# A change to a kernel

A Trainium2 kernel in raw Bass. Each change is traced through the code before it is run; then its result is given, and at the end why.

## The inputs

From the reference program:

~~~python
D_MODEL = 1024
BATCH = 1
SEQ = 512
DEPTH = 2
N_HEADS = 16
N_KV_HEADS = 2
HEAD_DIM = 64
GROUP = N_HEADS // N_KV_HEADS
ROT_DIM = HEAD_DIM // 4
ROPE_THETA = 500000.0
WINDOW = 128
BLOCK = 128
CONV_CH = D_MODEL // 2
CONV_WIDTH = 31
D_FF = -(-(8 * D_MODEL) // (3 * 256)) * 256
EPS = 1e-6
Q_W = N_HEADS * HEAD_DIM
KV_W = N_KV_HEADS * HEAD_DIM
IN_W = Q_W + 2 * KV_W + 2 * CONV_CH + 2 * D_MODEL
SPLITS = tuple(int(s) for s in np.cumsum([Q_W, KV_W, KV_W, CONV_CH, CONV_CH, D_MODEL])[:])
DEPTH_2 = 1
CHUNK = 128
RET_HEADS = 4
RET_DK = 128
RET_DV = 256
RET_QK_W = RET_HEADS * RET_DK
RET_V_W = RET_HEADS * RET_DV
SGU_GROUPS = 4
SGU_W = 1024
SGU_GW = SGU_W // SGU_GROUPS
D_FF_2 = 2816
CONV_W = 3
ROPE_BASE = 10000.0
IN_SPLITS = (RET_QK_W, RET_QK_W, RET_V_W, RET_V_W, SGU_W, SGU_W, D_MODEL, D_MODEL)
IN_W_2 = sum(IN_SPLITS)
_drawn_inputs = setup_inputs
def setup_inputs(seed=0):
    out = dict(first_inputs(seed))
    for name, value in second_inputs(seed + 1).items():
        if name != "x":
            out[name + "_2"] = value
    return out
def setup_inputs(seed=0):
    import zlib
    import numpy as np
    out = dict(_drawn_inputs(seed))
    spreads = {}
    factors = {'norm_mix': 3.009,
     'q_norm': 8.0,
     'k_norm': 8.0,
     'sinks': 18.089,
     'conv_ln_g': 3.41,
     'conv_ln_b': 3.681,
     'sgu_ln_b_2': 20.338,
     'b_spatial_2': 19.359,
     'conv_b_2': 4.06,
     'sgu_ln_g_2': 5.611,
     'g_post_mix_2': 3.79,
     'g_pre_ffn_2': 3.029,
     'g_post_ffn_2': 4.334}
    for name, (base, spread) in spreads.items():
        noise = np.random.default_rng([zlib.crc32(name.encode()), seed]).standard_normal(out[name].shape)
        drawn = base * np.exp(spread * noise) if base else spread * noise
        out[name] = __import__('jax').numpy.asarray(drawn.astype(out[name].dtype))
    for name, factor in factors.items():
        out[name] = (out[name] * factor).astype(out[name].dtype)
    return out
~~~

## The kernel

This version passes the check below. Parts that the changes do not touch are left out, as marked.

~~~python
# ... lines 1 to 4 stand in the diff
ALU = mybir.AluOpType
ACT = mybir.ActivationFunctionType
F32 = mybir.dt.float32
F32R = mybir.dt.float32r
P = 128
D = 1024
T = 512
KT = D // P
TB = T // P
DEPTH = 2
HEADS, KV_HEADS, HD = 16, 2, 64
QT = HEADS * HD // P
CONV_CH, TAPS = 512, 31
CT = CONV_CH // P
PADW = T + 32
FF = 2816
FT = FF // P
EPS = 1e-6
ROT = HD // 4
RH, DK, DV = 4, 128, 256
SGU_G = 4
# ... lines 26 to 32 stand in the diff
assert sum(map(sum, TAPS_U)) + sum(TAPS_KV) + sum(map(sum, TAPS_Q)) + sum(TAPS_B) == CT * TAPS
WARM = 6
TABLES_DURING = {0: (1, 2), 1: (3,)}
# ... lines 36 to 49 stand in the diff
C_N = 384
A_QN, A_KN, A_SINK, A_CW, A_CB, A_LG, A_LB, A_GF, A_GN = 0, 1, 2, 18, 142, 146, 150, 154, 162
A_N = 170
B_G0, B_GP, B_GF, B_GO, B_DL, B_CV = 0, 8, 16, 24, 32, 40
B_N = B_CV + 8 * FT
class Loops:
# ... lines 56 to 60 left out
        if sem.name not in self.counts:
# ... lines 62 to 64 left out
    def loop(self, start, end):
        key = (self.name, self.n_loops)
        self.n_loops += 1
        strides = self.strides.setdefault(key, {})
        with self.eng.Fori(start, end) as i:
            outer = {k: (c.base, c.n) for k, c in self.counts.items()}
            for k, c in self.counts.items():
                if strides.get(k, 0):
                    c.base, c.n = self.eng.snap(c.base + c.n + (i - start) * strides[k]), 0
            before = {k: c.n for k, c in self.counts.items()}
            yield i
            for k, c in self.counts.items():
                strides[k] = c.n - before.get(k, 0)
        for k, c in self.counts.items():
            base, n = outer.get(k, (0, 0))
            c.base, c.n = base, n + (end - start) * strides[k]
class Count:
    def __init__(self, eng, sem):
        self.eng, self.sem, self.base, self.n = eng, sem, 0, 0
    def up(self, by=1):
        self.n += by
        return by
    def skip(self, by=1):
        self.n += by
    def next(self, by=1):
        self.n += by
        return self.base + self.n
    def now(self, back=0):
        return self.base + (self.n - back)
def program(nc, W, X, CONST, PARL, PARS, ROPE1, ROPE2, SGT, DIST, GOUT, OUT, strides):
    with ExitStack() as ctx:
# ... lines 96 to 103 left out
        raw = sb("w_raw", [P, 2, CH])
        whi = sb("w_hi", [P, 2, CH], F32R)
        wlo = sb("w_lo", [P, 2, CH], F32R)
# ... lines 107 to 110 left out
        parl = sb("parl", [P, A_N])
        pars = sb("pars", [P, B_N])
        rstd = sb("rstd", [P, T])
# ... lines 114 to 116 left out
        tA = sb("tA", [P, T + 2])
        tB = sb("tB", [P, T + 2])
        tC = sb("tC", [P, T])
        tD = sb("tD", [P, T])
# ... lines 121 to 132 left out
        xh = sb("in_hi", [P, KT, T], F32R)
        (xf,) = phase(("in_sum", [P, KT, T], F32))
        xl = sb("in_lo", [P, KT, T], F32R)
        _, _, w3 = phase(("act_hi__", [P, FT, T], F32), ("act__", [P, FT - 2, T], F32), ("w_third_sum", [P, 2, CH // 4], F32))
        acth, actl = phase(("act_hi", [P, FT, T], F32R), ("act_lo", [P, FT, T], F32R))
        _, actf = phase(("act_hi_", [P, FT, T], F32R), ("act", [P, FT, T], F32))
        early = [P, 3, KT // 2, T // 2]
        erh, erl = phase(("early_hi", early, F32R), ("early_lo", early, F32R))
        _, erf = phase(("early_hi_", early, F32R), ("early", early, F32))
        (ga, y, apad, qr, _, kd, _, va, _, pr, pt, _, rope1) = phase(
            ("gate_a", [P, KT, T], F32), ("conv_y", [P, CT, T], F32), ("conv_in", [P, CT, PADW], F32),
            ("q", [P, 2, T], F32), ("q_pad", [P, 2, T], F32), ("k", [P, 2, T], F32),
            ("k_pad", [P, 2, T], F32), ("v", [P, TB, 2, 128], F32), ("v_pad", [P, TB, 4, 128], F32),
            ("probs", [P, 2, 4, 256], F32), ("probs_turned", [P, 2, 896], F32), ("probs_pad", [P, 2, 896], F32),
            ("rope1", [P, 2, T], F32))
        _, _, cvh, _, gb2, gb4, gb3, mh, ml, cvl, gb67, gb01, gb5 = phase(
# ... lines 149 to 154 left out
        (us, sv, _, _, gtab, btab, st, _, bsp, wspr) = phase(
            ("u_gelu", [P, KT, T], F32), ("sv", [P, TB, D], F32), ("sv_pad", [P, TB, D], F32),
            ("sv_pad_", [P, TB, D], F32), ("sgu_g", [P, D], F32), ("sgu_b", [P, D], F32),
            ("bn", [P, TB, 2, 6], F32), ("sgu_pad", [P, 2 * D - TB * 2 * 6], F32),
            ("sgu_bias", [P, SGU_G, P], F32), ("w_sp", [P, SGU_G, P], F32))
        _, _, _, yh, yl = phase(
# ... lines 161 to 168 left out
        _, _, dist = phase(("msgu_d", [P, KT, T], F32), ("og_d", [P, KT // 2, T], F32), ("dist", [P, 2, DWIN], F32))
        _, _, ogh, ogl, ar = phase(
# ... lines 171 to 175 left out
        mm = [psum("mm0", [P, T]), psum("mm1", [P, T])]
        sp = [psum("sp0", [P, 4, 256]), psum("sp1", [P, 4, 256])]
        spf = [t[:, :, :].rearrange("p a b -> p (a b)") for t in sp]
# ... lines 179 to 194 left out
        s_whi = sem("w_hi_ready")
        s_w = sem("w_ready")
        s_mm = sem("tile_ready")
        s_half = sem("half_done")
        s_mmf = sem("tile_taken")
# ... lines 200 to 202 left out
        s_val = sem("vector_value")
# ... lines 204 to 207 left out
        s_sq = sem("square_ready")
        s_sum = sem("square_added")
# ... lines 210 to 237 left out
        s_do = sem("vector_own")
# ... lines 239 to 254 left out
        s_so = sem("weight_operand_ready")
        s_ds = sem("weight_sum_by_vector")
# ... lines 257 to 259 left out
        s_sm = sem("strassen_product_ready")
        s_sc = sem("product_copied")
        s_sv = sem("product_taken")
        s_cv = sem("kept_act_ready")
# ... lines 264 to 268 left out
        TH = T // 2
        gout = sq[:, :, :].rearrange("p a t -> p (a t)")
        up_banks = [(mm[0][:], mm[1][:]), (spf[0][:, 0:T], spf[0][:, T:2 * T])]
        four = (*up_banks[0], *up_banks[1])
# ... lines 273 to 277 left out
        two = onr[:, 1, 0:P:HD].bitcast(F32)
        ems, kt, kr, ks = (ga[:, k, :] for k in range(4, KT))
        LEAD = TAPS - 1
        def tile(t, m, lo=0, hi=T):
            if isinstance(m, int):
                return t[:, m, lo:hi]
            return t[:, bass.ds(m, 1), lo:hi].rearrange("p a t -> p (a t)")
        def col(t, c):
            return t[:, c:c + 1] if isinstance(c, int) else t[:, bass.ds(c, 1)]
# ... lines 287 to 289 left out
        OP = CH // 4
        quarters = tuple(slice(i * OP, (i + 1) * OP) for i in range(4))
        parts = tuple(slice(i * OP // 2, (i + 1) * OP // 2) for i in range(2))
        A12, A22, A21, A11 = (slice(i * OP, (i + 1) * OP) for i in range(4))
        T1, T2, B21, B11, T3, T4, B22 = range(7)
        first_half, second_half = slice(0, TH), slice(TH, T)
# ... lines 296 to 301 left out
        def spot(t, n):
            return t[:, n // 4, n % 4 * OP:n % 4 * OP + OP]
# ... lines 304 to 309 left out
        bank_x = [four[0][:, 0:TH], four[1][:, 0:TH]]
        bank_y = [spf[a][:, 0:TH] for a in range(2)]
        bank_z = [spf[a][:, T:T + TH] for a in range(2)]
        banks_yz = [sp[a][:, 0:4:2, :] for a in range(2)]
        copies_12 = [tD[:], sq[:, 0, :]]
# ... lines 315 to 320 stand in the diff
            L = Loops(e, "sp", strides)
            w_free, raw_q, k_in, k_turned = (L.count(s) for s in (s_w, s_qr, s_kr, s_kt))
            operands = L.count(s_so)
            def load_free(n, slot, read, cols=CH):
                e.wait_ge(s_so, read)
                e.dma_start(raw[:, slot, 0:cols],
                            W[bass.ds(n, 1), :, 0:cols].rearrange("a p c -> (a p) c")).then_inc(s_raw[slot], 16)
            def swap_pairs(dst, src):
                for to, at in ((0, 1), (1, 0)):
                    e.dma_start(dst[to:P:PAIR, :], src[at:P:PAIR, :]).then_inc(s_sw, 16)
            def swap_halves(dst, src, told):
                for to, at in ((slice(0, DK // 2), slice(DK // 2, DK)), (slice(DK // 2, DK), slice(0, DK // 2))):
                    e.dma_start(dst[to, :], src[at, :]).then_inc(told, 16)
            def load(n, slot, cols=CH):
                e.wait_ge(s_w, w_free.next())
                e.dma_start(raw[:, slot, 0:cols],
                            W[bass.ds(n, 1), :, 0:cols].rearrange("a p c -> (a p) c")).then_inc(s_raw[slot], 16)
            def stage(n0, pairs, cols=(CH, CH)):
                with L.loop(0, pairs) as i:
                    for c in range(2):
                        load(n0 + i * 2 + c, c, cols[c])
            def first_weights(n, cs, landed):
                e.dma_start(raw[:, n, cs], W[n:n + 1, :, cs].rearrange("a p c -> (a p) c")).then_inc(landed, 16)
            def x_tiles(a, b, landed):
                e.dma_start(x[:, a:b, :], X[a:b].rearrange("k p t -> p k t")).then_inc(landed, 16)
# ... lines 346 to 364 left out
            with L.loop(0, DEPTH) as l:
# ... lines 366 to 394 left out
                def pair_weights(n_pair, slot, free, free_third):
                    e.wait_ge(s_so, free)
                    for cs, told in ((slice(2 * OP, CH), s_front[slot]), (slice(0, 2 * OP), s_raw[slot])):
                        e.dma_start(raw[:, slot, cs],
                                    W[bass.ds(n_pair, 1), :, cs].rearrange("a p c -> (a p) c")).then_inc(told, 16)
                    e.wait_ge(s_so, free_third)
                    e.dma_start(w3[:, slot, :], W[bass.ds(n_pair, 1), :, A21].rearrange("a p c -> (a p) c")).then_inc(s_w3[slot], 16)
                for slot in range(2):
                    e.dma_start(w3[:, slot, :],
                                W[bass.ds(n + (gate_up + slot), 1), :, A21].rearrange("a p c -> (a p) c")).then_inc(s_w3[slot], 16)
                pair_weights(n + (gate_up + 2), 0, operands.now(-5), operands.now(-6))
                pair_weights(n + (gate_up + 3), 1, operands.now(-12), operands.now(-13))
                operands.skip(16)
                with L.loop(0, L_GU // 2 - 2) as i:
# ... lines 409 to 421 stand in the diff
            sg = SGT[:, 2 * D:].rearrange("p (a g q) -> p a g q", a=2, g=SGU_G)
            for t, src in ((gtab, SGT[:, 0:D]), (btab, SGT[:, D:2 * D]), (bsp, sg[:, 0]), (wspr, sg[:, 1])):
                e.dma_start(t[:], src).then_inc(s_tab, 16)
            load(n + 2, 0)
            w_free.skip(1)
            load(n + 3, 1)
            stage(n + 4, (S_SV + S_U + S_SGU) // 2 - 2)
# ... lines 429 to 456 left out
        def _(e):
            L = Loops(e, "pool", strides)
            sq_in, added, zeroed = L.count(s_sq), L.count(s_sum), L.count(s_zs)
# ... lines 460 to 523 left out
        def _(e):
            L = Loops(e, "act", strides)
            whi_out, tiles, half, taken = L.count(s_whi), L.count(s_mm), L.count(s_half), L.count(s_mmf)
# ... lines 527 to 529 left out
            sqq, sq_out, added = L.count(s_sqq), L.count(s_sq), L.count(s_sum)
            scores, mxs, ex, turned, copied, gate = (L.count(s) for s in (s_s, s_m, s_e, s_pt, s_pc, s_ga))
            root, gel, par, r2 = L.count(s_rs), L.count(s_gel), L.count(s_par), L.count(s_r2)
            high, sums = L.count(s_sh), L.count(s_ds)
            done, copies = L.count(s_sm), L.count(s_sc)
# ... lines 535 to 542 left out
            def prep(slot, cols=CH, after_half=False):
                e.wait_ge(s_raw[slot], raws[slot].next(16))
                if after_half:
                    e.wait_ge(s_half, half.next())
                else:
                    e.wait_ge(s_mm, tiles.now())
                e.activation(whi[:, slot, 0:cols], raw[:, slot, 0:cols], ACT.Copy).then_inc(s_whi, whi_out.up())
# ... lines 550 to 553 left out
            def prep_part(slot, cs):
                e.activation(whi[:, slot, cs], raw[:, slot, cs], ACT.Copy).then_inc(s_whi, whi_out.up())
            def inverse_root(src, dst, signal=None):
                e.activation(src, src, ACT.Ln).then_inc(s_ao, own.up())
                e.wait_ge(s_ao, own.now())
                told = signal or fn
                e.activation(dst, src, ACT.Exp, scale=-0.5).then_inc(told.sem, told.up())
            def hi(dst, src, scale=1.0):
                e.activation(dst, src, ACT.Copy, scale=scale).then_inc(s_fn, fn.up())
            def square(src, k):
                e.activation(tile(sq, k), src, ACT.Square).then_inc(s_sq, sq_out.up())
# ... lines 565 to 656 left out
            for l in range(0, DEPTH):
# ... lines 658 to 760 left out
                def high_of(n, src):
                    e.activation(spot(whi, n), src, ACT.Copy).then_inc(s_sh, high.up())
# ... lines 763 to 765 left out
                def landed(slot):
                    e.wait_ge(s_raw[slot], raws[slot].next(16))
# ... lines 768 to 784 left out
                def squared(m, d):
                    e.wait_ge(s_sum, added.next())
                    square(x[:, m, :], d)
# ... lines 788 to 874 left out
                def silu():
                    e.wait_ge(s_val, val.next())
                    e.activation(tC[:], tA[:, 0:T], ACT.Silu).then_inc(s_fn, fn.up())
                def gated_pair(p, m, split):
                    last = p == FT - 1
                    e.wait_ge(s_ds, sums.next())
                    e.wait_ge(s_sm, done.now(1))
                    high_of(5, raw[:, p % 2, A12])
                    copied_out(copy_1[p % 2], bank_x[p % 2], 0)
                    if not last:
                        e.wait_ge(s_sm, done.now())
# ... lines 886 to 891 left out
                    if not last:
                        e.wait_ge(s_sm, done.now(-3))
                        first_and_second_high(p + 1)
                        e.wait_ge(s_sm, done.now(-4))
                        landed((p + 1) % 2)
                        other_highs(p + 1)
                        done.skip(7)
                    if split:
# ... lines 900 to 938 stand in the diff
            for i in range(2):
                prep(0, after_half=True)
                if i == 0:
                    e.wait_ge(s_msf, misc_taken.next())
                    inverse_root(tD[:], rstd[:], signal=root)
# ... lines 944 to 1151 left out
        def _(e):
# ... lines 1153 to 1184 left out
            def prep(slot, cols=CH, first=0):
                e.wait_ge(s_whi, whi_in.next())
                TT(wlo[:, slot, first:cols], raw[:, slot, first:cols], r32(whi[:, slot, first:cols]),
                   ALU.subtract).then_inc(s_w, w_out.up())
# ... lines 1189 to 1202 left out
            def lo(dst, src, hi_, out=None):
                e.wait_ge(s_fn, fn.next())
                told = out or sub
                TT(dst, src, r32(hi_), ALU.subtract).then_inc(told.sem, told.up())
            def in_lo(m, g):
                e.wait_ge(s_fn, fn.next())
                STT(tile(xl, m), tile(x, m), g, r32(tile(xh, m)), ALU.mult, ALU.subtract).then_inc(s_in, in_out.up())
            def last_square():
                e.wait_ge(s_sq, squares.next(KT))
                e.wait_ge(s_sum, added.next(KT - 1))
                TT(ssum[:], ssum[:], sq[:, (KT - 1) % 2, :], ALU.add).then_inc(s_sum, added.up())
            def prep_and_sum():
                e.wait_ge(s_whi, whi_in.next())
                for cs in (slice(0, CH // 2), slice(CH // 2, CH)):
                    TT(wlo[:, 1, cs], raw[:, 1, cs], r32(whi[:, 1, cs]), ALU.subtract).then_inc(s_w, w_out.up())
                    if cs.start == 0:
                        lo(ssr[:], ssum[:], sumh[:], rot)
# ... lines 1220 to 1277 left out
            for l in range(0, DEPTH):
# ... lines 1279 to 1485 left out
                def low_of(n, src):
                    e.wait_ge(s_sh, highs.next())
                    TT(spot(wlo, n), src, r32(spot(whi, n)), ALU.subtract).then_inc(s_so, operands.up())
# ... lines 1489 to 1650 left out
                for p in range(2, FT - 1):
                    gated_pair(p, p - 1, p > KEPT)
                gate_takes(FT - 2, 1)
                low_of(5, raw[:, 1, A12])
                silu = fn.next()
                low_of(4, w3[:, 1, :])
# ... lines 1657 to 1698 stand in the diff
                e.wait_ge(s_gel, gel.next())
                e.bn_stats(st[:, b, i, :], sv[:, b, i * T:i * T + T]).then_inc(s_do, own.up())
            for i in range(2):
                prep(0)
                if i == 0:
# ... lines 1704 to 1706 left out
                for b in range(TB):
                    e.wait_ge(s_mm, tiles.next())
                    TS(sv[:, b, i * T:i * T + T], four[wide_banks[b]], rt[:, b:b + 1], None, ALU.mult).then_inc(s_mmf, taken.up())
# ... lines 1710 to 1720 left out
            for c in range(S_U):
                step(TS(sv[:, c, :], sv[:, c, :], mv[:, c, 0:1], mv[:, c, 1:2], ALU.subtract, ALU.mult))
                step(TT(sv[:, c, :], sv[:, c, :], gtab[:], ALU.mult))
                TT(sv[:, c, :], sv[:, c, :], btab[:], ALU.add).then_inc(s_sub, sub.up())
# ... lines 1725 to 1912 left out
            first, second = halves
# ... lines 1914 to 2005 left out
        def _(e):
            L = Loops(e, "pe", strides)
            w_in, tiles, half, taken = L.count(s_w), L.count(s_mm), L.count(s_half), L.count(s_mmf)
            misc, misc_taken, inp, sub, rot = (L.count(s) for s in (s_ms, s_msf, s_in, s_sub, s_rot))
# ... lines 2010 to 2012 left out
            sums, k_turned, k_doubled = (L.count(s) for s in (s_hs, s_kt, s_kd))
            combos, operands, done = L.count(s_cmb), L.count(s_so), L.count(s_sm)
            copies, products, kept = L.count(s_sc), L.count(s_sv), L.count(s_cv)
# ... lines 2016 to 2020 left out
            def mm3(out, ah, al, bh, bl, first, last, **kw):
                if out.shape[-1] == 256:
                    out, bh, bl = (t[:, ::-1] for t in (out, bh, bl))
                MM(out, ah, bh, start=first, stop=False, **kw)
                MM(out, ah, bl, start=False, stop=False, **kw)
                return MM(out, al, bh, start=False, stop=last, **kw)
# ... lines 2027 to 2034 stand in the diff
                return ins
            def out_tile(bank, slot, at, hi_, lo_, n_k, ready=None):
                e.wait_ge(s_mmf, taken.next())
                product(bank, slot, at, hi_, lo_, range(n_k), ready).then_inc(s_mm, tiles.up())
            def small(lhs, rhs, src=None):
                if src is not None:
# ... lines 2041 to 2048 left out
            def tile_with_sum(bank, slot, at, n, low, j=0):
# ... lines 2050 to 2052 left out
                product(bank, slot, at + n, xh, xl, range(n, KT), first=False).then_inc(s_mm, tiles.up())
# ... lines 2054 to 2057 left out
            def first_pair():
                e.wait_ge(s_mmf, taken.next())
                for k in range(KT):
                    if k % HK == 0:
                        e.wait_ge(s_w, w_in.next())
# ... lines 2063 to 2069 left out
                e.wait_ge(s_w, w_in.next())
# ... lines 2071 to 2074 left out
                product(1, 1, KT - 1, xh, xl, range(KT - 1, KT), first=False).then_inc(s_mm, tiles.up())
                e.wait_ge(s_w, w_in.next())
                product(3, 1, KT, xh, xl, range(KT)).then_inc(s_mm, tiles.up())
# ... lines 2078 to 2080 left out
            def pair(hi_, lo_, ready=None, norm=False):
                for c in range(2):
                    e.wait_ge(s_w, w_in.next())
                    for d in range(2):
                        if norm and c == 0 and d == 1:
# ... lines 2086 to 2106 stand in the diff
                        e.wait_ge(s_cmb, combos.now(-ready(k)))
                    a = slice(k * P, k * P + P)
                    ins = mm3(out, spot(whi, n)[:, a], spot(wlo, n)[:, a], token_operand(HIGH, o, k),
                              token_operand(LOW, o, k), start and k == 0, k == HK - 1, skip_group_check=True)
                ins.then_inc(s_sm, done.up())
            def operand(n):
                e.wait_ge(s_so, operands.now(-n))
            def first_gated_pair():
# ... lines 2115 to 2120 left out
                e.wait_ge(s_sc, copies.now(-1))
# ... lines 2122 to 2125 left out
                e.wait_ge(s_sc, copies.now(-2))
                operand(6)
                times(bank_x[0], 4, T3, False, later(5))
                e.wait_ge(s_sc, copies.now(-3))
# ... lines 2130 to 2161 left out
            def gated_pair(p):
                a = p % 2
                last = p == FT - 1
# ... lines 2165 to 2299 left out
            def token_major(slot, bank, b, ready=None, free=taken):
                e.wait_ge(free.sem, free.next())
                ts = slice(b * P, (b + 1) * P)
                for k in range(KT):
                    if ready is not None:
                        e.wait_ge(ready.sem, ready.next())
# ... lines 2306 to 2309 left out
            def wide(slot, b, ready=None, parts=False):
                ts = slice(b * P, (b + 1) * P)
                for j in range(KT // 2):
                    k = slot * (KT // 2) + j
                    if parts and j % 2 == 0:
                        e.wait_ge(s_w, w_in.next())
                    if ready is not None:
                        e.wait_ge(ready.sem, ready.next())
                    ws = slice(T * j, T * j + T)
                    ins = mm3(four[wide_banks[b]], xh[:, k, ts], xl[:, k, ts], whi[:, slot, ws], wlo[:, slot, ws],
                              k == 0, k == KT - 1)
# ... lines 2321 to 2327 stand in the diff
            sum_halves(0, ssr[:])
            e.wait_ge(s_w, w_in.next(2))
            for b in range(TB):
                wide(1, b, None if b else inp).then_inc(s_mm, tiles.up())
                if b == 1:
                    e.wait_ge(s_rs, 1)
                    by_tokens(rstd)
            e.wait_ge(s_w, w_in.next())
# ... lines 2336 to 2338 left out
            ins.then_inc(s_half, half.up())
            e.wait_ge(s_w, w_in.next())
# ... lines 2341 to 2345 left out
            e.wait_ge(s_sub, sub.next(S_U))
# ... lines 2347 to 2421 left out
            first, second = halves
# ... lines 2423 to 2480 left out
            def turn_x(b):
# ... lines 2482 to 2486 left out
                for m in range(KT):
                    bank = (left, right)[m // TB]
# ... lines 2489 to 2505 left out
            last = S_DOWN - 1
# ... lines 2507 to 2534 left out
def rope_tables(theta, rot, width):
    half = rot // 2
# ... lines 2537 to 2555 left out
def kernel(**inputs):
# ... lines 2557 to 2559 left out
    W = np.zeros((N_CHUNKS, P, CH), np.float32)
    at = [0]
    def tiles_chunk(*tiles):
        c = 0
        for m, c0 in tiles:
            kt = m.shape[0] // P
            W[at[0], :, c:c + kt * P] = m[:, c0:c0 + P].reshape(kt, P, P).transpose(1, 0, 2).reshape(P, kt * P)
            c += kt * P
        at[0] += 1
    def columns_chunk(m, c0):
        W[at[0]] = m[:, c0:c0 + 256].reshape(KT, P, 256).transpose(1, 0, 2).reshape(P, CH)
        at[0] += 1
    def wide_chunks(m, c0):
        for r in (m[:D // 2], m[D // 2:]):
            W[at[0]] = r[:, c0:c0 + T].reshape(KT // 2, P, T).transpose(1, 0, 2).reshape(P, CH)
            at[0] += 1
    def all_tiles(m, order=range(KT)):
        for c in range(0, KT, 2):
            tiles_chunk((m, order[c] * P), (m, order[c + 1] * P))
    def up_chunks(m, parts=(0, 1, 2, 3)):
        for t in range(FT):
# ... lines 2581 to 2590 stand in the diff
    q_w, kv_w = HEADS * HD, KV_HEADS * HD
    u0 = q_w + 2 * kv_w
    ga0 = u0 + 2 * CONV_CH
    for l in range(DEPTH):
        w = np.array(a["w_in"][l])
        qk = w[:, :q_w + kv_w].reshape(D, HEADS + KV_HEADS, HD)
# ... lines 2597 to 2640 left out
        W[at[0]] = a["w_down_2"][2 * c * P:2 * (c + 1) * P].reshape(2, P, D).transpose(1, 0, 2).reshape(P, CH)
# ... lines 2642 to 2661 left out
    for _ in range(2):
# ... lines 2663 to 2669 left out
~~~

## The check

Each version is built for the chip and then run in the instruction-level simulator with its race detector on. The run must end, and the outputs must be finite and agree with the reference within bounds. A version can fail by a data race, a semaphore race, a deadlock, NaN or inf, wrong values, a read of memory that it has not written, or a refusal by the build. The simulator fills memory that was never written with NaN and refuses most reads of bytes that still belong to an earlier tile.

## Change 1, to the kernel above

~~~diff
--- before.py
+++ after.py
@@ -1,4 +1,5 @@
 from contextlib import ExitStack, contextmanager
+import itertools
 import concourse.bass as bass
 from concourse import mybir
 import numpy as np
@@ -26,7 +27,6 @@
 DWIN = T + (TB - 1) * P
 CH = 2048
 PAIR = HD // (ROT // 2)
-HALF = FT // 2 * P
 TAPS_U, TAPS_KV = ((2, 3), (3, 3, 1), (3, 2, 3)), (1, 1, 1)
 TAPS_Q = ((2, 0, 3, 1, 2),) + (QT - 1) * ((2, 2, 2, 1, 3),)
 TAPS_B = (2, 1, 7, 5, 6, 2)
@@ -36,14 +36,22 @@
 LN_EXP = "natural_log_exp_and_others"
 SIGMOID = "sigmoid_and_others"
 SILU = "silu_and_others"
-L_UG, L_KV, L_QG, L_GB, L_CO, L_OUT, L_GU, L_DOWN = 4, 2, 8, 4, 2, 4, 22, 16
+L_UG, L_KV, L_QG, L_GB, L_CO, L_OUT, L_GU, L_DOWN = 4, 2, 8, 4, 2, 4, 22, 12
 L_CHUNKS = L_UG + L_KV + L_QG + L_GB + L_CO + L_OUT + L_GU + L_DOWN
 S_SV, S_U, S_SGU, S_RET, S_AR, S_RO, S_OUT, S_UP, S_DOWN = 4, 4, 8, 12, 4, 4, 4, 22, 11
 L_MM = 58
 KEPT = 12
 OUT_ORDER = (0, 4, 1, 5, 2, 6, 3, 7)
 GATE_UP = L_UG + L_KV + L_QG + L_GB + L_CO + L_OUT
-DOWN_ORDER = tuple(range(KEPT, FT)) + tuple(range(KEPT))
+BLOCK = 4
+PLAIN = tuple(range(KEPT, FT)) + tuple(range(2 * BLOCK, KEPT))
+DOWN_STEPS = ((False, 0), (False, 1), (True, 0), (True, 1), (False, 2), (True, 2), (False, 3), (True, 3))
+RING, N_SPOTS = 8, 7
+DOWN_CHUNKS = tuple(n for blocks, _ in DOWN_STEPS for n in ((7,) if blocks else (4, 3)))
+DOWN_ENDS = tuple(itertools.accumulate(DOWN_CHUNKS))
+D_SPOTS = DOWN_ENDS[-1]
+BLOCK_AT = (0, 3, 3, 3, 1, 2, 0)
+UP_FREES = (0, 1, 3, 4, 5, 6, 2, 7)
 S_CHUNKS = S_SV + S_U + S_SGU + S_RET + S_AR + S_RO + S_OUT + S_UP + S_DOWN
 N_CHUNKS = DEPTH * L_CHUNKS + S_CHUNKS
 C_ID, C_MASK = 0, 128
@@ -315,6 +323,22 @@
         copy_1, copy_2 = ([t[:, h] for t in copies_12] for h in (first_half, second_half))
         copy_5 = [tB[:, TH:T], sq[:, 1, 0:TH]]
         minus_g = sm[:, 0, :]
+        TD4, TD1, TD2, TD3 = range(4)
+        sum_11, sum_w = spf[1][:, 0:TH], spf[1][:, T:T + TH]
+        def down_bank(p):
+            return (four[0], four[1]) if p % 2 == 0 else (four[3], four[2])
+        def down_sum(t, o):
+            return t[:, 2 * o:2 * o + 2, :].rearrange("p a (b c) -> p (a b) c", b=2)
+        def down_spot(n):
+            blocks, p = DOWN_STEPS[n // N_SPOTS]
+            return blocks, p, n % N_SPOTS
+        def down_raw(n):
+            blocks, _, j = down_spot(n)
+            c = next(i for i, end in enumerate(DOWN_ENDS) if n < end)
+            q = BLOCK_AT[j] if blocks else n - (DOWN_ENDS[c] - DOWN_CHUNKS[c])
+            return c, raw[:, c % 2, quarters[q]]
+        def spot_freed(n):
+            return UP_FREES[n] if n < RING else n
         block = ctx.enter_context(nc.Block())
         @block.sync
         def _(e):
@@ -409,13 +433,14 @@
                     for c in range(2):
                         pair_weights(n + (gate_up + 4) + i * 2 + c, c, operands.now(-1), operands.now(-3))
                         operands.skip(5)
-                load_free(n + (L_CHUNKS - L_DOWN), 0, operands.now(-1), HALF)
+                load_free(n + (L_CHUNKS - L_DOWN), 0, operands.now(-1))
                 operands.skip(5)
-                load_free(n + (L_CHUNKS - L_DOWN + 1), 1, operands.now(-1), HALF)
+                load_free(n + (L_CHUNKS - L_DOWN + 1), 1, operands.now(-1), DOWN_CHUNKS[1] * OP)
                 operands.skip(2)
-                stage(n + (L_CHUNKS - L_DOWN + 2), L_DOWN // 2 - 1, (HALF, HALF))
-                load(n + L_CHUNKS, 0)
-                load(n + (L_CHUNKS + 1), 1)
+                for c in range(2, L_DOWN + 2):
+                    cols = DOWN_CHUNKS[c] * OP if c < L_DOWN and DOWN_CHUNKS[c] == 3 else CH
+                    load_free(n + (L_CHUNKS - L_DOWN + c), c % 2, operands.now(-DOWN_ENDS[c - 2]), cols)
+                operands.skip(D_SPOTS)
             n = DEPTH * L_CHUNKS
             w_free.skip(1)
             e.wait_ge(s_mmf, DEPTH * L_MM + 2)
@@ -900,39 +925,95 @@
                         act_high(m)
                 for p in range(2, FT):
                     gated_pair(p, p - 1, p > KEPT)
-                def prep_down(slot, product):
-                    landed(slot)
-                    e.wait_ge(s_sm, done.now(-product))
-                    e.activation(whi[:, slot, 0:HALF], raw[:, slot, 0:HALF], ACT.Copy).then_inc(s_whi, whi_out.up())
+                print('ACT',high.now(),sums.now(),done.now(),val.now(),fn.now(),copies.now(),taken.now(),added.now())
+                up_done = done.now()
+                def spot_done(n):
+                    e.wait_ge(s_sm, up_done + 7 + n + 1)
+                def spot_high(n):
+                    blocks, _, j = down_spot(n)
+                    c, src = down_raw(n)
+                    if n == DOWN_ENDS[c] - DOWN_CHUNKS[c]:
+                        landed(c % 2)
+                    if blocks and j in (2, 3, 5, 6):
+                        e.wait_ge(s_ds, sums.now(-{2: 1, 3: 3, 5: 2, 6: 4}[j]))
+                        if j == 6:
+                            sums.skip(4)
+                    e.wait_ge(s_sm, up_done + spot_freed(n))
+                    high_of(n % RING, src)
                 def kept_high(m):
                     hi(acth[:, m, :], actf[:, m, :])
-                prep_down(0, 3)
-                e.wait_ge(s_sm, done.now(-4))
-                kept_high(0)
-                kept_high(1)
+                def block_copy(i, dst):
+                    spot_done(i)
+                    e.activation(dst, sum_11, ACT.Copy).then_inc(s_sc, copies.up())
+                def down_sum_high(o):
+                    e.wait_ge(s_val, val.next())
+                    hi(down_sum(xh, o), down_sum(xf, o))
+                def next_high(m):
+                    hi(xh[:, m, :], x[:, m, :], parl[:, m + A_GN:m + A_GN + 1])
+                def x_squares(p, final=False):
+                    e.wait_ge(s_val, val.next(2))
+                    if final:
+                        next_high(2 * p)
+                        next_high(2 * p + 1)
+                    for d, m in enumerate((2 * p + 1, 2 * p)):
+                        squared(m, d)
+                for n in range(3):
+                    spot_high(n)
+                e.wait_ge(s_sm, up_done + 4)
+                kept_high(2 * BLOCK)
+                kept_high(2 * BLOCK + 1)
                 silu()
-                kept_high(2)
+                kept_high(2 * BLOCK + 2)
                 act_high(FT - 1)
-                prep_down(1, 7)
-                done.skip(7)
-                for m in range(3, KEPT):
-                    kept_high(m)
-                def down(m, d, cols=HALF):
-                    prep(0, min(cols, CH // 2) if cols == CH else cols, after_half=True)
-                    if cols == CH:
-                        prep_part(0, slice(CH // 2, CH))
-                    tiles.skip(1)
-                    prep(1, cols)
-                    e.wait_ge(s_sum, added.next())
-                    taken.skip(1)
-                    e.wait_ge(s_val, val.next())
-                    hi(tile(xh, m), tile(x, m), col(parl, m + A_GN))
-                    square(tile(x, m), d)
-                for i in range(0, KT // 2 - 1):
-                    down(i * 2, 0)
-                    down(i * 2 + 1, 1)
-                down(KT - 2, 0)
-                down(KT - 1, 1, CH)
+                spot_high(3)
+                kept_high(2 * BLOCK + 3)
+                for n in range(4, RING):
+                    spot_high(n)
+                done.skip(7 + D_SPOTS)
+                for i in range(D_SPOTS):
+                    blocks, p, j = down_spot(i)
+                    final = p == KT // 2 - 1
+                    if i == 0:
+                        hi(acth[:, 0:BLOCK, first_half], actf[:, 0:BLOCK, first_half])
+                    if i == 1:
+                        hi(acth[:, BLOCK:2 * BLOCK, :], actf[:, BLOCK:2 * BLOCK, :])
+                    if i == 2:
+                        down_sum_high(TD1)
+                        down_sum_high(TD2)
+                    if i == 3:
+                        down_sum_high(TD3)
+                        down_sum_high(TD4)
+                    if blocks and j == 0:
+                        if p:
+                            e.wait_ge(s_mmf, taken.now(-2 * p))
+                        block_copy(i, tD[:, first_half])
+                    if blocks and j == 3:
+                        block_copy(i, tD[:, second_half])
+                    if blocks and j == 5:
+                        block_copy(i, tC[:, first_half])
+                    if i + RING < D_SPOTS:
+                        spot_high(i + RING)
+                    if i > 0 and down_spot(i - 1)[0] and j == 1 and DOWN_STEPS[i // N_SPOTS - 1][0]:
+                        x_squares(DOWN_STEPS[i // N_SPOTS - 1][1])
+                    if blocks and final:
+                        if j == 0:
+                            landed(0)
+                            prep_part(0, slice(0, CH // 2))
+                        if j == 1:
+                            spot_done(i)
+                            next_high(0)
+                            next_high(1)
+                        if j == 2:
+                            spot_done(i)
+                            prep_part(0, slice(CH // 2, CH))
+                        if j == 3:
+                            for m in (2, 3, 4, 5):
+                                next_high(m)
+                landed(1)
+                spot_done(D_SPOTS - 1)
+                prep_part(1, slice(0, CH))
+                x_squares(KT // 2 - 1, True)
+                taken.skip(KT)
                 sum_hi()
             e.preload_act_table_set(LN_EXP)
             e.wait_ge(s_tab, 64)
@@ -1657,42 +1738,104 @@
                 act_of(FT - 2, FT - 2, 2, val, silu)
                 act_low(FT - 2)
                 up_takes(FT - 1, 5, 2)
-                prep(0, HALF)
+                print('DVE',highs.now(),wsums.now(),done.now(),val.now(),fn.now(),copies.now(),taken.now(),added.now())
+                up_done = done.now()
+                def spot_low(n):
+                    blocks, _, j = down_spot(n)
+                    c, src = down_raw(n)
+                    low_of(n % RING, src)
+                    a11, a12, a21, a22 = (raw[:, c % 2, q] for q in quarters)
+                    if blocks and j == 1:
+                        e.wait_ge(s_so, operands.now())
+                        TT(a22, a21, a22, ALU.add).then_inc(s_ds, wsums.up())
+                        e.wait_ge(s_ds, wsums.now())
+                        TT(a21, a11, a21, ALU.subtract).then_inc(s_ds, wsums.up())
+                    if blocks and j == 2:
+                        e.wait_ge(s_so, operands.now())
+                        TT(a22, a22, a11, ALU.subtract).then_inc(s_ds, wsums.up())
+                        e.wait_ge(s_ds, wsums.now())
+                        TT(a11, a12, a22, ALU.subtract).then_inc(s_ds, wsums.up())
+                spot_low(0)
+                spot_low(1)
                 def kept_low(m):
                     lo(actl[:, m, :], actf[:, m, :], acth[:, m, :], kept)
-                kept_low(0)
+                kept_low(2 * BLOCK)
                 gate_takes(FT - 1, 6)
-                kept_low(1)
+                kept_low(2 * BLOCK + 1)
                 last_silu = fn.next()
-                kept_low(2)
+                spot_low(2)
+                kept_low(2 * BLOCK + 2)
                 act_of(FT - 1, FT - 1, 7, val, last_silu)
-                done.skip(7)
+                done.skip(7 + D_SPOTS)
                 act_low(FT - 1)
-                prep(1, HALF)
-                for m in range(3, KEPT):
-                    kept_low(m)
-                def down(m, d, cols=HALF):
-                    if cols == CH:
-                        prep(0, CH // 2)
-                        prep(0, CH, CH // 2)
-                    else:
-                        prep(0, cols)
-                    e.wait_ge(s_mm, tiles.next())
-                    scaled = (tA, tB)[d][:, 0:T]
-                    TT(scaled, mm[d][:], rstd[:], ALU.mult).then_inc(s_mmf, taken.up())
+                kept_low(2 * BLOCK + 3)
+                for n in range(3, RING):
+                    spot_low(n)
+                b11, b12 = actf[:, 0:BLOCK, first_half], actf[:, 0:BLOCK, second_half]
+                b21, b22 = actf[:, BLOCK:2 * BLOCK, first_half], actf[:, BLOCK:2 * BLOCK, second_half]
+                def down_sum_low(o):
+                    lo(down_sum(xl, o), down_sum(xf, o), down_sum(xh, o), kept)
+                def second_row_takes(p):
+                    e.wait_ge(s_sc, copies.now(-3))
+                    TT(tC[:, second_half], sum_w, tC[:, first_half], ALU.add).then_inc(s_do, own.up())
+                    e.wait_ge(s_val, val.now())
+                    e.wait_ge(s_do, own.now())
+                    TT(tB[:, 0:T], down_bank(p)[1], tC[:], ALU.add).then_inc(s_mmf, taken.up())
+                def first_row_takes(p, i):
+                    e.wait_ge(s_sm, up_done + 7 + i + 1)
+                    TT(tA[:, 0:T], down_bank(p)[0], tD[:], ALU.add).then_inc(s_mmf, taken.up())
                     e.wait_ge(s_mmf, taken.now())
-                    TT(tile(x, m), tile(x, m), scaled, ALU.subtract).then_inc(s_val, val.up())
-                    in_lo(m, col(parl, m + A_GN))
-                    if cols == CH:
-                        last_square()
-                        prep_and_sum()
-                    else:
-                        prep(1, cols)
-                for i in range(0, KT // 2 - 1):
-                    down(i * 2, 0)
-                    down(i * 2 + 1, 1)
-                down(KT - 2, 0)
-                down(KT - 1, 1, CH)
+                    for t in (tB, tA):
+                        TT(t[:, 0:T], t[:, 0:T], rstd[:], ALU.mult).then_inc(s_do, own.up())
+                    for m, t, back in ((2 * p + 1, tB, 1), (2 * p, tA, 0)):
+                        e.wait_ge(s_do, own.now(back))
+                        TT(x[:, m, :], x[:, m, :], t[:, 0:T], ALU.subtract).then_inc(s_val, val.up())
+                    copies.skip(3)
+                for i in range(D_SPOTS):
+                    blocks, p, j = down_spot(i)
+                    final = p == KT // 2 - 1
+                    if i == 0:
+                        TT(down_sum(xf, TD1), b12, b11, ALU.subtract).then_inc(s_val, val.up())
+                        e.wait_ge(s_val, val.now())
+                        TT(down_sum(xf, TD2), b22, down_sum(xf, TD1), ALU.subtract).then_inc(s_val, val.up())
+                    if i == 1:
+                        TT(down_sum(xf, TD3), b22, b12, ALU.subtract).then_inc(s_val, val.up())
+                        e.wait_ge(s_val, val.now(1))
+                        TT(down_sum(xf, TD4), b21, down_sum(xf, TD2), ALU.subtract).then_inc(s_val, val.up())
+                    if i == 2:
+                        e.wait_ge(s_val, val.now())
+                        lo(actl[:, 0:BLOCK, first_half], b11, acth[:, 0:BLOCK, first_half], kept)
+                        lo(actl[:, BLOCK:2 * BLOCK, :], actf[:, BLOCK:2 * BLOCK, :], acth[:, BLOCK:2 * BLOCK, :], kept)
+                    if i == 3:
+                        down_sum_low(TD1)
+                        down_sum_low(TD2)
+                    if i == 4:
+                        down_sum_low(TD3)
+                        down_sum_low(TD4)
+                    if blocks and j == 3:
+                        e.wait_ge(s_sc, copies.now(-2))
+                        TT(tD[:, second_half], sum_w, tD[:, second_half], ALU.add).then_inc(s_do, own.up())
+                    if blocks and j == 5:
+                        second_row_takes(p)
+                    if blocks and j == 6:
+                        first_row_takes(p, i)
+                    if i + RING < D_SPOTS:
+                        spot_low(i + RING)
+                    if blocks and final:
+                        if j == 0:
+                            prep(0, CH // 2)
+                        if j == 1:
+                            in_lo(0, col(parl, A_GN))
+                            in_lo(1, col(parl, A_GN + 1))
+                        if j == 2:
+                            prep(0, CH, CH // 2)
+                        if j == 3:
+                            for m in (2, 3, 4, 5):
+                                in_lo(m, col(parl, m + A_GN))
+                in_lo(KT - 2, col(parl, KT - 2 + A_GN))
+                in_lo(KT - 1, col(parl, KT - 1 + A_GN))
+                last_square()
+                prep_and_sum()
             mean_square(D, tD[:])
             e.memset(ssum[:], 0.0).then_inc(s_do, own.up())
             def piece(b, i):
@@ -2027,8 +2170,7 @@
             def product(bank, slot, at, hi_, lo_, ks, ready=None, first=True, last=True):
                 for j, k in enumerate(ks):
                     if ready is not None:
-                        told = ready[k >= KEPT] if isinstance(ready, tuple) else ready
-                        e.wait_ge(told.sem, told.next())
+                        e.wait_ge(ready.sem, ready.next())
                     a = slice((at + j) * P, (at + j + 1) * P)
                     ins = mm3(four[bank], whi[:, slot, a], wlo[:, slot, a], hi_[:, k, :], lo_[:, k, :],
                               first and j == 0, last and j == len(ks) - 1)
@@ -2086,21 +2228,64 @@
                             tile_with_sum(1, 0, KT, 2, ssr[:])
                         else:
                             out_tile(d, c, KT * d, hi_, lo_, KT, ready if c == d == 0 else None)
+            def plain_part(p, n):
+                bank = down_bank(p)
+                if p > 1:
+                    e.wait_ge(s_mmf, taken.now(-2 * p))
+                for t in range(BLOCK * N_SPOTS):
+                    d, j = t // len(PLAIN), t % len(PLAIN)
+                    k, a = PLAIN[j], slice(t % BLOCK * P, t % BLOCK * P + P)
+                    if t % BLOCK == 0:
+                        operand(n + 1)
+                    if p == 0 and j == 0:
+                        e.wait_ge(s_sv, products.now(0 if d else 3))
+                    if p == 0 and d == 0:
+                        told = kept if k < KEPT else sub
+                        e.wait_ge(told.sem, told.next())
+                    ins = mm3(bank[d], spot(whi, n % RING)[:, a], spot(wlo, n % RING)[:, a],
+                              acth[:, k, :], actl[:, k, :], j == 0, j == len(PLAIN) - 1)
+                    if t % BLOCK == BLOCK - 1:
+                        ins.then_inc(s_sm, done.up())
+                        n += 1
+            def block_times(out, n, hi_, lo_, start):
+                operand(n + 1)
+                for k in range(BLOCK):
+                    a = slice(k * P, k * P + P)
+                    ins = mm3(out, spot(whi, n % RING)[:, a], spot(wlo, n % RING)[:, a], hi_[:, k, :], lo_[:, k, :],
+                              start and k == 0, k == BLOCK - 1, skip_group_check=True)
+                ins.then_inc(s_sm, done.up())
+            def acts(k, half):
+                return acth[:, k:k + BLOCK, half], actl[:, k:k + BLOCK, half]
+            def sums_of(o):
+                return down_sum(xh, o), down_sum(xl, o)
+            def block_part(p, n):
+                first, second = down_bank(p)
+                if p == 0:
+                    e.wait_ge(s_cv, kept.now(-1))
+                e.wait_ge(s_sc, copies.now())
+                block_times(sum_11, n, *acts(0, first_half), True)
+                if p == 0:
+                    e.wait_ge(s_cv, kept.next(6))
+                block_times(second[:, first_half], n + 1, *sums_of(TD4), False)
+                if p:
+                    e.wait_ge(s_mmf, taken.now(-(2 * p + 1)))
+                block_times(sum_w, n + 2, *sums_of(TD1), True)
+                e.wait_ge(s_sc, copies.now(-1))
+                block_times(sum_11, n + 3, *sums_of(TD2), False)
+                block_times(first[:, first_half], n + 4, *acts(BLOCK, first_half), False)
+                e.wait_ge(s_sc, copies.now(-2))
+                block_times(sum_11, n + 5, *sums_of(TD3), False)
+                block_times(first[:, second_half], n + 6, *acts(BLOCK, second_half), False)
+                copies.skip(3)
             def down():
-                def two(ready):
-                    for d in range(2):
-                        e.wait_ge(s_w, w_in.next())
-                        e.wait_ge(s_mmf, taken.next())
-                        if ready is not None:
-                            e.wait_ge(s_sv, products.now(0 if d else 3))
-                        ins = product(d, 0, 0, acth, actl, DOWN_ORDER[:FT // 2], None if d else ready, last=False)
-                        ins.then_inc(s_half, half.up())
-                        e.wait_ge(s_w, w_in.next())
-                        ins = product(d, 1, 0, acth, actl, DOWN_ORDER[FT // 2:], None if d else ready, first=False)
-                        ins.then_inc(s_mm, tiles.up())
-                two((kept, sub))
-                with L.loop(1, KT // 2):
-                    two(None)
+                print('PE',operands.now(),0,done.now(),0,0,copies.now(),taken.now())
+                for i, (blocks, p) in enumerate(DOWN_STEPS):
+                    if blocks:
+                        block_part(p, i * N_SPOTS)
+                    else:
+                        plain_part(p, i * N_SPOTS)
+                operands.skip(D_SPOTS)
+                taken.skip(KT)
             def times(out, n, o, start, ready=None):
                 for k in range(HK):
                     if ready is not None:
@@ -2321,7 +2506,7 @@
                 return ins
             e.wait_ge(s_mmf, taken.next())
             for b in range(TB):
-                if b == TB - 1:
+                if b == TB - 2:
                     e.wait_ge(s_mmf, taken.next())
                 ins = wide(0, b, None if b else inp, parts=b == 0)
             ins.then_inc(s_half, half.up())
@@ -2581,10 +2766,18 @@
             tiles_chunk((m, t * P), (m, FF + t * P))
             W[at[0] - 1] = W[at[0] - 1].reshape(P, 4, CH // 4)[:, list(parts)].reshape(P, CH)
     def down_chunks(m):
-        m = m.reshape(FT, P, D)[list(DOWN_ORDER)].reshape(FF, D)
-        for c in range(KT):
-            for h in range(2):
-                tiles_chunk((m[h * HALF:(h + 1) * HALF], c * P))
+        m = m.reshape(FT, P, KT, P)
+        for blocks, p in DOWN_STEPS:
+            if blocks:
+                tiles = [(k, 2 * p + i) for i in range(2) for k in range(2 * BLOCK)]
+                parts = (tiles,)
+            else:
+                tiles = [(k, 2 * p + i) for i in range(2) for k in PLAIN]
+                parts = (tiles[:4 * BLOCK], tiles[4 * BLOCK:])
+            for part in parts:
+                for i, (k, t) in enumerate(part):
+                    W[at[0], :, i * P:(i + 1) * P] = m[k, :, t, :]
+                at[0] += 1
     parl = np.zeros((DEPTH, P, A_N), np.float32)
     pars = np.zeros((P, B_N), np.float32)
     by_tile = lambda v: v.reshape(-1, P).T
~~~

### Trace

1. The diff, in order.
- Import of `itertools`; `HALF` and `DOWN_ORDER` go; `L_DOWN` goes 16 to 12; tables for `DOWN_STEPS`, `DOWN_ENDS`, `UP_FREES` appear.
- Helpers: `down_bank`, `sum_11`/`sum_w` (two halves of `spf[1]`), `down_spot`, `spot_freed`.
- Sync: the down loads wait on `s_so` instead of `s_w`.
- ACT: weight highs go through an 8-spot ring of `whi`; block copies go to tD/tC; `x_squares` replaces the per-tile square.
- DVE: lows, in-place weight sums, token sums in `xf`, takes, x updates.
- PE: `plain_part`, `block_part`; one wait moves to `b == TB - 2`.
- Host: `down_chunks` is repacked.

2. Sizes. `PLAIN` is 10 + 4 = 14 tiles; two output tiles give 28 = `BLOCK * N_SPOTS`. Four plain steps give chunks of 4 and 3 spots, four block steps one chunk each: 12 chunks, equal to `L_DOWN`. `D_SPOTS` is 56. A block chunk holds 16 tiles, 2048 columns, as quarters A11, A12, A21, A22, which is how DVE unpacks them.

3. Is the block algebra right? Spots read A11, A22, A21+A22 (S1), S1-A11 (S2), A12, A11-A21 (S3), A12-S2 (S4). `sum_11` takes A11·B11, then S2·T2, then S3·T3; `sum_w` takes S1·T1; `second` gets A22·(B21-T2); `first` gets A12·B21 and S4·B22. The copies are P1, P1+P6 and P1+P6+P7, and DVE adds `sum_w` to the last two. These are the Winograd outputs, so the values close.

4. In-place sums in `raw`. Spot 2 waits one `s_ds` increment, spot 3 three, spot 5 two, spot 6 four, matching the order of the four `TT`s. Each `TT` over a quarter follows a low that followed the ACT high of it. Closed.

5. The ring. Spot n ≥ 8 waits `up_done + n`; its previous user n-8 ends at `up_done + 7 + (n - 8) + 1`, the same number. For n = 8 that is 8, for n = 55 it is 55. Closed.

6. PSUM. `sum_11` starts at fp32 column 0 of `spf[1]` and `sum_w` at 512, separate 2 KiB banks, so one start flag does not clear the other's bits (the Trainium skill, PSUM page, gives a zero region of one bank). PE waits `copies.now(-1)` and `(-2)` before writing `sum_11` again, and `taken.now(-(2 * p + 1))` before `sum_w`. ACT's base for `taken` stands in omitted lines; its wait `taken.now(-2 * p)` before tD is not judged.

7. Loads. Chunk c waits `operands.now(-DOWN_ENDS[c - 2])`, the last low of the chunk in that slot. For c = 2 that is four lows, and `spot_low(3)` does not need chunk 2. The `s_w` increments and waits of the old down part leave together. Closed.

8. Does ACT consume every x update? DVE signals `s_val` twice per p in `first_row_takes`:
`TT(x[:, m, :], x[:, m, :], t[:, 0:T], ALU.subtract).then_inc(s_val, val.up())`.
ACT calls `x_squares` under
`if i > 0 and down_spot(i - 1)[0] and j == 1 and DOWN_STEPS[i // N_SPOTS - 1][0]:`.
With j = 1, i-1 has j = 0 in the same step, so `down_spot(i - 1)[0]` is the kind of the current step, not of the one before. Both the current and the previous step must be blocks.
- Step 3, i = 22: step 3 is (True, 1), step 2 is (True, 0): `x_squares(0)` runs.
- Step 4, i = 29: down_spot(28) is (False, 2): not called, so `x_squares(1)` is lost.
- Step 5, i = 36: the previous step 4 is plain: not called.
- Step 6, i = 43: down_spot(42) is (False, 3): `x_squares(2)` is lost.
- Step 7, i = 50: the previous step is plain: not called.
After the loop `x_squares(KT // 2 - 1, True)` runs. Two calls occur where four are needed.

9. What does the last call wait for? Let V be ACT's `val` after the four `down_sum_high` waits. `x_squares(0)` waits V + 2. The last call, p = 3, then waits V + 4, which DVE reaches when pair 1 is updated at its i = 27. The update of x[7] and x[6] brings V + 8. So this wait passes long before those tiles are written.

10. Is there another order between the two? ACT first does `landed(1)`, met by a load that waits on the 56 lows, the last issued at i = 47; `spot_done(D_SPOTS - 1)`, product 56 on PE; and `prep_part(1, slice(0, CH))`. DVE at i = 55 waits the same product 56 in `first_row_takes(3, 55)`, then issues an add, two multiplies by rstd, and the subtractions into x[7] and x[6]. ACT issues `next_high(6)`, `next_high(7)` and squares of x[7], x[6]. Both engines leave from the same event with nothing from DVE's subtraction to ACT. `squared` waits only on `s_sum`, additions of earlier squares. The Trainium skill (architecture page) says engines run in parallel and meet only through semaphores. The reads of x[6] and x[7] by ACT and the writes by DVE are unordered.

11. Timing estimate for that pair. `prep_part` covers 2048 elements at about 0.83 ns each, near 2 µs by the ScalarE page. DVE's four 512-element operations before the x[6] write take a similar time. The accesses fall close together, and x[6] may be read before its update.

12. What follows? ACT issues four squares in a layer's down part, while DVE's `last_square` does `squares.next(KT)`, waiting for eight. `s_sq` stops four short, so a hang stands behind the race, in layer 0. Before that point neither engine depends on the missing squares: DVE reaches `last_square` only after the x updates and `in_lo` of the last tiles.

13. Other places: the `print` lines execute in Python at build time and alter no instruction. The fn order (kept 8, 9, silu, 10, act, 11, blocks, sums, then inputs) agrees on ACT and DVE.

14. Weighing. Both faults follow from the same condition and hold on every schedule. The unordered access to x[6] and x[7] is met earlier, at the final `x_squares`; the wait on eight squares comes later. The forecast is a data race on x, with a deadlock as the close alternative should the detector not stop at the access.

Verdict before the run: it fails with a data race (chance of passing: 3 in 100).

### Result

The version failed with a data race.

~~~text
RaceCondition: Single-core race (core 0)
WRITE(x) without proper synchronization with prior op READ(x) which is Activation instruction #640, but this WRITE is only synchronized with Activation instructions through #636.
Prior Instruction I-2444 : ACT Activation wait:S[square_added]>=19 out=[dt.float32@sq_set:[[1024, 128], [1, 512]]] in=[dt.float32@x_set+3584:[[4096, 128], [1, 512]], 0, 1, 0] func=ActivationFunctionType.Square  update:S[square_ready]++1
Current Instruction I-6301 : DVE TensorTensor wait:S[vector_own]>=269 out=[dt.float32@x_set+3584:[[4096, 128], [1, 512]]] in=[dt.float32@x_set+3584:[[4096, 128], [1, 512]], dt.float32@tB_set:[[514, 128], [1, 512]]] op=AluOpType.subtract  update:S[vector_value]++1
~~~

## Trying a fix

Steps 8 to 10 found it: I-2444 is ACT's square of x[7] (offset 3584 = 7 * 512), and I-6301 is DVE's subtraction of tB into that tile. The guard must test only the previous step, and must exclude step 0, where index -1 names a block step.

~~~diff
--- before.py
+++ after.py
@@ -994,5 +994,5 @@
                     if i + RING < D_SPOTS:
                         spot_high(i + RING)
-                    if i > 0 and down_spot(i - 1)[0] and j == 1 and DOWN_STEPS[i // N_SPOTS - 1][0]:
+                    if i >= N_SPOTS and j == 1 and DOWN_STEPS[i // N_SPOTS - 1][0]:
                         x_squares(DOWN_STEPS[i // N_SPOTS - 1][1])
                     if blocks and final:
~~~

The calls now fall at i = 22, 29 and 43, each after DVE's updates at 20, 27 and 41, so the final call waits for V + 8 and eight squares reach `last_square`. ACT has already issued the highs that DVE needs before those updates, so no circular wait appears. The risk is a fault hidden in left-out counts, such as ACT's base for `taken` or the next layer's bank waits. Chance of passing: 85 in 100.

The patched version passed the check.

The run confirms that the race was the missing calls: with one guard line changed, the check passes; the patched version was not run on a chip. The patch cures the fault, since each pair's squares now follow that pair's updates. It gives up no part of the change, and no other place needs mending.

## Why change 1 failed

Where each write of an engine steps the same semaphore, a wait for a count covers a write only when the value waited for takes in that write's increment and those before it. Here the value comes from the waiting engine's own counter, so that counter must have been stepped for every earlier increment. Before the change, `down` in ACT took one `val.next()` for each tile, against one increment per tile in DVE, so no update could be skipped. After it, the guard dropped the calls for pairs 1 and 2, so the last call waited for V + 4, while the update of x[7] brings V + 7 and that of x[6] brings V + 8. A chip could therefore read x[7] before its update.

The trace in hindsight. The forecast was right. Steps 8 to 10 decided it: two calls for four, a wait of V + 4 against V + 8, and no edge from DVE's subtraction.

Step 4 is false in "Each `TT` over a quarter follows a low that followed the ACT high of it": the original A21 has no spot. Its overwrite is safe because DVE waited for spot 1's high, issued after ACT's `landed`, and then waited on `s_ds` for the first `TT`, which reads A21. Step 1's "the down loads wait on `s_so` instead of `s_w`" is false for the first two, which used `load_free` before. Its "two halves of `spf[1]`" is also false: `sum_11` and `sum_w` are columns 0 to 255 and 512 to 767 of 1024, a quarter each.

Step 6 left `taken` to omitted lines, and the pass closes that doubt for the simulator. Step 12's hang, eight squares awaited with four issued in this pass, never showed, because the race stopped the run first; the patched version issues eight.

To carry over. When a loop consumes a producer's counts under a condition, list every trip on which it fires and compare the increments that those trips take with the ones that the producer makes. A missed call makes a later counted wait pass early.
